# A change to a kernel

A Trainium2 kernel in raw Bass. Each change is traced through the code before it is run; then its result is given, and at the end why.

## The inputs

From the reference program:

~~~python
D_MODEL = 1024
BATCH = 1
SEQ = 512
DEPTH = 1
GRID_W = 64
CTX_LEN = 256
NA_HEADS = 8
NA_HEAD_DIM = 64
NA_WIDTH = NA_HEADS * NA_HEAD_DIM
NA_KH = 8
NA_KW = 16
NA_QB_W = 16
NA_KB_W = NA_QB_W + NA_KW
NA_NCB = GRID_W // NA_QB_W
HG_HEADS = 4
HG_DK = 128
HG_WIDTH = HG_HEADS * HG_DK
HG_CHUNK = 64
MIX_WIDTH = NA_WIDTH + HG_WIDTH
IN_COLS = 3 * NA_WIDTH + 5 * HG_WIDTH
PEER_HEADS = 8
PEER_NKEYS = 128
PEER_EXPERTS = PEER_NKEYS * PEER_NKEYS
PEER_TOPK = 16
PEER_DQ = 256
PEER_BLOCK = 128
N_MOD = 6
EPS = 1e-6
DEPTH_2 = 2
BLOCK = 128
RET_HEADS = 4
RET_DIM = 128
SB_HEADS = 8
SB_DIM = 64
DIFF_HEADS = 8
DIFF_DIM = 64
REL_BUCKETS = 32
REL_MAX_DIST = 128
D_FF = 2816
CONV_W = 3
ALPHA = (2 * DEPTH_2) ** 0.25
BETA = (8 * DEPTH_2) ** -0.25
LN_EPS = 1e-5
ROPE_BASE = 10000.0
RET_W = RET_HEADS * RET_DIM
SB_W = SB_HEADS * SB_DIM
EVEN_IN = 4 * RET_W + 3 * SB_W
EVEN_SPLITS = [RET_W, 2 * RET_W, 3 * RET_W, 4 * RET_W, 4 * RET_W + SB_W, 4 * RET_W + 2 * SB_W]
def setup_inputs(seed=0):
    out = dict(first_inputs(seed))
    for name, value in second_inputs(seed + 1).items():
        if name != "x":
            out[name + "_2"] = value
    return out
def setup_inputs(seed=0):
    import zlib
    import numpy as np
    out = dict(_drawn_inputs(seed))
    spreads = {}
    factors = {'b_mod': 4.555,
     'norm1': 4.495,
     'norm2': 13.128,
     'na_rpb': 8.0,
     'hg_lb': 4.556,
     'hg_norm': 5.717,
     'lam_q1_2': 8.0,
     'lam_k1_2': 8.0,
     'lam_q2_2': 42.44,
     'lam_k2_2': 33.528,
     'subln_g_2': 27.516,
     'conv_b_2': 6.339}
    for name, (base, spread) in spreads.items():
        noise = np.random.default_rng([zlib.crc32(name.encode()), seed]).standard_normal(out[name].shape)
        drawn = base * np.exp(spread * noise) if base else spread * noise
        out[name] = jnp.asarray(drawn.astype(out[name].dtype))
    for name, factor in factors.items():
        out[name] = (out[name] * factor).astype(out[name].dtype)
    return out
~~~

## The kernel

This version passes the check below. Parts that the changes do not touch are left out, as marked.

~~~python
from contextlib import ExitStack
import concourse.bass as bass
import numpy as np
from concourse import mybir
F32 = mybir.dt.float32
F32R = mybir.dt.float32r
U32 = mybir.dt.uint32
U8 = mybir.dt.uint8
ALU = mybir.AluOpType
ACT = mybir.ActivationFunctionType
AX = mybir.AxisListType
P = 128
D = 1024
KT = D // P
S = 512
C = 256
GRID_W, ROWS = 64, 8
NA_HEADS, NA_KH, NA_KW, QB, KB = 8, 8, 16, 16, 32
NCB = GRID_W // QB
# ... lines 20 to 23 left out
PEER_HEADS, NKEYS, TOPK = 8, 128, 16
SLOTS = PEER_HEADS * TOPK
TT = S // P
RET_HEADS, SB_HEADS, DIFF_HEADS = 4, 8, 8
D_FF = 2816
FT = D_FF // P
# ... lines 30 to 34 left out
LN_MIN = 2.0 ** -63
LN_EXP, SILU = "natural_log_exp_and_others", "silu_and_others"
# ... lines 37 to 46 stand in the diff
            ("up0", 2 * FT), ("down0", FT),
            ("dq", 8), ("dk", 8), ("dv", 8), ("out_o", 8), ("up1", 2 * FT), ("down1", FT)]
FIRST, NCHUNK = {}, 0
for _name, _n in SECTIONS:
    FIRST[_name] = NCHUNK
    NCHUNK += _n
COPIES_AFTER, _n = {}, 0
for _c in range(FIRST["q"], FIRST["rq"]):
    if _c < FIRST["q"] + 3:
        _more = 0
# ... lines 57 to 66 stand in the diff
SPLIT_FROM, _n = {}, 0
for _name, _tiles in [("h1", KT), ("hc", KT), ("mix1", KT), ("h2", KT), ("x2", KT), ("mix2", KT), ("x3", KT), ("x4", KT),
                      ("mix3", KT), ("x5", KT)]:
    SPLIT_FROM[_name] = _n
    _n += _tiles
NORM_FROM = {name: KT * j for j, name in enumerate(("h1", "hc", "h2", "x2", "x3", "x4", "x5", "out"))}
# ... lines 73 to 77 left out
for _name, _n in PARAMS:
    PCOL[_name] = (NPAR, _n)
    NPAR += _n
def build(nc, t):
    ctx = ExitStack()
    place = {}
    with ctx:
# ... lines 85 to 93 left out
        def sem(name):
            return ctx.enter_context(nc.semaphore(name))
        RING = sb("RING", [P, NSLOT, BLK * P])
        RHI = sb("RHI", [P, NSLOT, BLK * P], F32R)
        XL, XC = sb("XL", [P, KT, S]), sb("XC", [P, KT, C])
        HL, HC = sb("HL", [P, KT, S]), sb("HC", [P, KT, C])
        AR = sb("AR", [P, 30720])
        PAR = sb("PAR", [P, NPAR])
        IDN, ONES = sb("IDN", [P, P]), sb("ONES", [P, P])
        IDN_R = sb("IDN_R", [P, P], F32R)
        MOD = sb("MOD", [P, 48, 2])
# ... lines 105 to 108 left out
        RLO, HL_R, HC_R, XC_R = (over(n, F32R) for n in ("RING", "HL", "HC", "XC"))
        RHI_F = over("RHI", F32)
        PS = ctx.enter_context(nc.psum_tensor("PS", [P, 8 * 512], F32))
        PEER_UV = nc.dram_tensor("peer_uv", (NKEYS * NKEYS, 2 * D), F32, kind="Internal").ap()
        def bank(b, a=0, n=512):
            return PS[:, b * 512 + a:b * 512 + a + n]
        def ar(a, n):
            return AR[:, a:a + n]
# ... lines 117 to 121 left out
        chunk_used = sem("chunk_used")
# ... lines 123 to 133 left out
        class Steps:
            def __init__(self, eng, s):
                self.eng, self.s, self.n = eng, s, 0
            def done(self, ins):
                ins.then_inc(self.s, 1)
                self.n += 1
# ... lines 140 to 166 left out
        H1S, HCS, H2S = (over_mix, HL_R), (XC_R, HC_R), (parts_at(8192), parts_at(12288))
        MIXS, X2S, X4S = (parts_at(8192), over_mix), (over_mix, HL_R), (parts_at(16384), parts_at(20480))
        XFS = (parts_at(22528), parts_at(26624))
        FACTS = (parts_at(0, FT), parts_at(FT * S, FT))
# ... lines 171 to 175 left out
        FULL = ar(FT * S, FT * S).rearrange("p (a b) -> p a b", a=FT)
# ... lines 177 to 192 left out
        HLF, HCF, XCF = (x[:].rearrange("p k s -> p (k s)") for x in (HL, HC, XC))
# ... lines 194 to 203 left out
        NA_STEPS = NA_HEADS // 2 * NCB
# ... lines 205 to 212 left out
        HT = ar(0, 4096).rearrange("p (a b) -> p a b", a=TT)
        KEYS = ar(4096, 2048).rearrange("p (a b) -> p a b", a=16)
        Q2 = ar(6144, 2048).rearrange("p (a b) -> p a b", a=4)
        SCALL = ar(16384, 2048 * TT).rearrange("p (t a b) -> p t a b", t=TT, a=16)
        SC = [SCALL[:, j] for j in range(TT)]
        SC2 = ar(24576, 2048).rearrange("p (a b) -> p a b", a=16)
        V16 = ar(26624, 256).rearrange("p (a b) -> p a b", a=16)
        I16 = ar(26880, 256).bitcast(U32).rearrange("p (a b) -> p a b", a=16)
        I16F = ar(27136, 256)
        TOP = ar(27392, 128).rearrange("p (a b) -> p a b", a=8)
        POS, POSH, POSL = (ar(27520 + 128 * j, 128).bitcast(U32) for j in range(3))
        POSHF, POSLF, SEL1, SEL2, EXPV = (ar(27904 + 128 * j, 128) for j in range(5))
        SUMV = ar(28544, 8)
        IDX = XCF[:, 0:512].bitcast(U32)
# ... lines 227 to 235 stand in the diff
        DECAY = four(19456)
        PAST, NPAST, NTRI, NONE = (ar(21504 + 128 * j, 128) for j in range(4))
        SDEC = NP_
        RO = EW[:, 0:2048].rearrange("p (a b) -> p a b", a=4)
        RSQ = HLF[:, 0:2048].rearrange("p (a b) -> p a b", a=4)
        RST = HLF[:, 2048:4096].rearrange("p (a b) -> p a b", a=4)
        SBL, SBP = [HLF[:, 0:SBW], EW[:, 0:SBW]], [HLF[:, SBW:2 * SBW], EW[:, SBW:2 * SBW]]
        SBA = [HLF[:, 2 * SBW:3 * SBW], ar(14336, SBW), ar(14336 + SBW, SBW)]
# ... lines 244 to 246 left out
        DQL, DKL = over("AR", F32R, [P, KT, S], 0), over("AR", F32R, [P, KT, S], 4096)
        DK, STRIP = eight(4096), eight(12288)
        DQH = over("AR", F32R, [P, KT, S], 24576)
        DKH = [over("AR", F32R, [P, S], 28672 + S * h)[:] for h in range(4)] + [
# ... lines 251 to 258 left out
        DNM, DRS, DRI = SMALL[:, 0:64], SMALL[:, 64:128], SMALL[:, 128:192]
# ... lines 260 to 283 left out
        ho = {k: sem(f"ho_{k}") for k in ("o", "sq", "sum", "root")}
        wq_evac, ht_full, ht_evac = sem("wq_evacuated"), sem("ht_full"), sem("ht_evacuated")
# ... lines 286 to 291 stand in the diff
        tile_added = sem("tile_added")
        strip_split = sem("strips_split")
# ... lines 294 to 297 left out
        up_sems = {k: sem(f"up_{k}") for k in ("c", "half", "evac", "sg", "full", "high", "act", "down")}
        up = [{"use": l, **up_sems} for l in range(2)]
        df = {k: sem(f"df_{k}") for k in ("lam", "lams", "lame", "late", "s", "max", "exp", "w", "t", "wt", "av", "o",
                                          "squares", "root", "scaled", "scaled_last", "turned")}
        dv_evac = sem("dv_evacuated")
# ... lines 303 to 308 stand in the diff
            sp.dma_start(PAR[:], t["par"]).then_inc(par_in, 16)
            sp.dma_start(XL[:], t["xl"]).then_inc(s_in, 16)
            sp.dma_start(XC[:], t["xc"]).then_inc(s_in, 16)
            sp.dma_start(IDN[:], t["ident"]).then_inc(s_in, 16)
            sp.dma_start(ONES[:], t["ones"]).then_inc(s_in, 16)
            for c in range(FIRST["rq"]):
                if c >= NSLOT:
                    sp.wait_ge(chunk_used, c - NSLOT + 1)
# ... lines 317 to 319 left out
            with sp.Fori(FIRST["rq"] // NSLOT, NCHUNK // NSLOT) as g:
                for j in range(NSLOT):
                    sp.wait_ge(chunk_used, g * NSLOT + (j - NSLOT + 1))
                    sp.dma_start(RING[:, j, :], t["wstream"][g * NSLOT + j]).then_inc(w_landed[j], 16)
            sp.wait_ge(phase, 4 * 17)
            sp.dma_start(t["out"], XL[:]).then_inc(s_out, 16)
            sp.wait_ge(s_out, 16)
# ... lines 327 to 332 stand in the diff
            pool.dma_start(XCF, t["level_masks"]).then_inc(s_hm, 16)
            pool.wait_ge(s_bt, 16)
            for i in range(2 * NA_STEPS):
                pair, b = divmod(i // 2, NCB)
                h = 2 * pair + i % 2
                off = QB * b - KC0[b]
# ... lines 339 to 345 stand in the diff
            pool.wait_ge(s_hm, 16)
            pool.tensor_copy(HM, XCF).then_inc(masks_ready, 1)
            pool.memset(MROWS[2], 0.0).then_inc(phase, 1)
            pool.wait_ge(phase, 4 * 3)
            for d in range(2):
# ... lines 351 to 353 left out
                for y in range(14):
                    m, half = 1 << (y // 2), y % 2
# ... lines 356 to 359 left out
                    lo, hi = slice(0, m), slice(m, 2 * m)
# ... lines 361 to 367 left out
                for n, b in enumerate(HG_BLOCKS):
                    if n in (2, 4):
                        after(pool, s, "qk", 13 if n == 2 else 14, 14)
                    u = slice(4 * b, 4 * b + 4)
# ... lines 372 to 393 stand in the diff
            barrier(pool, 9)
            pool.wait_ge(proj[1], 8)
            pool.wait_ge(s_even, 64)
            rotary(pool, steps, RK, RKR, HCF)
            barrier(pool, 10)
            for src, turned in ((SBQ, SBQ_TURNED), (SBK, SBK_TURNED)):
                for r, to in zip(HALVES, HALVES[::-1]):
                    pool.dma_start(turned[to], src[r]).then_inc(sb_turned, 16)
# ... lines 402 to 405 left out
            for h in range(DBY_POOL):
                pool.wait_ge(df["root"], h + 1)
                for ib in range(TT):
                    o = DO[:, h, P * ib:P * ib + P]
                    ins = pool.tensor_scalar(o, o, DROOT[:, TT * h + ib:TT * h + ib + 1], None, ALU.mult)
                ins.then_inc(df["scaled"], 1)
# ... lines 412 to 414 left out
        def _(pe):
            def split(name, k):
                pe.wait_ge(x_split, SPLIT_FROM[name] + k + 1)
            def parts(c, k):
# ... lines 419 to 425 stand in the diff
                for k in range(KT if together else 0):
                    if lead is not None:
                        lead(k)
                    split(name, k)
                    for i in range(together):
                        mm = three_passes(to(i), parts(c + i, k), tile(xs, k), pe, k == 0, k == KT - 1)
# ... lines 432 to 438 stand in the diff
                    if b >= 3:
                        if isinstance(free, dict):
                            after(pe, free, "res", b - 2, KT)
                        else:
                            pe.wait_ge(free, b - 2)
                    for k in range(KT):
                        mm = three_passes(to(b), parts(c + i, k), tile(xs, k), pe, k == 0, k == KT - 1)
                    if xs2 is not None:
                        for k in range(KT):
# ... lines 448 to 457 stand in the diff
                    pe.wait_ge(free, base)
                for j in range(4):
                    pe.wait_ge(w_split, nth_split(c + j) + 1)
                    for i, (xs, cols) in enumerate(stationary):
# ... lines 462 to 465 left out
                    mm.then_inc(chunk_used, 1)
# ... lines 467 to 488 left out
            def modulation(c, which, b):
# ... lines 490 to 495 left out
                mm.then_inc(chunk_used, len(which))
# ... lines 497 to 501 left out
            main, side = (lambda i: bank(i % 3)), (lambda i: bank(3 + i % 3, 0, C))
# ... lines 503 to 521 left out
            free = proj[0]
# ... lines 523 to 526 left out
                b = tiles(FIRST[name], 4, H1S, "h1", main, free, b, HCS, side)
            b = tiles(FIRST["hq"], 4, H1S, "h1", main, free, b)
            pe.wait_ge(free, b - 4)
            for i in range(10):
                pe.wait_ge(free, b - 2)
# ... lines 532 to 537 left out
                b = tiles(FIRST[name], 4, H1S, "h1", main, free, b, HCS, side)
            b = token_tiles(FIRST["i"], [(H1S, token_columns(n)) for n in range(4)]
                            + [(HCS, token_columns(n)) for n in range(2)], 0, free, b)
            pe.wait_ge(free, b)
# ... lines 542 to 591 left out
            for d in range(2):
# ... lines 593 to 595 left out
                for x in range(16):
                    half = x % 2
# ... lines 598 to 647 left out
            def turn_tokens(i):
                tt, half = divmod(i, 2)
                if i >= 3:
                    pe.wait_ge(ht_evac, i - 2)
                for j in range(4):
# ... lines 653 to 660 stand in the diff
                if q >= 2:
                    pe.wait_ge(pk_sc, q - 1)
                for tt in range(TT):
# ... lines 664 to 681 stand in the diff
            passing(pe, 9)
            keep_clock(5, 13)
            free = proj[1]
            b = 0
            for name in ("rq", "rk", "rg", "sq", "sk"):
                b = tiles(FIRST[name], 4, X2S, "x2", main, free, b)
# ... lines 688 to 702 left out
            def rt_values(t):
                pair, j = divmod(t, TT)
                for y in range(2):
# ... lines 706 to 709 left out
                    pe.matmul(bank(3 + y, P * j, S - P * j), RV[:, j, P * h:P * h + P],
                              SDEC[(2 * t + y) % 4][:, 0:S - P * j], start=(j == 0), stop=(j == TT - 1),
                              skip_group_check=True).then_inc(rt["av"], 1)
# ... lines 713 to 745 left out
            def sb_weights(h):
# ... lines 747 to 750 left out
                def add(bb, at, n, lhs, a):
                    for x in SBS[h % 2]:
                        mm = pe.matmul(bank(b + bb, at, n), lhs, x[:, a:a + n], start=False, stop=True,
                                       skip_group_check=True)
                    return mm
                pe.matmul(bank(b, 0, 512), IDN_R[:], npast.unsqueeze(1).to_broadcast([P, 4, P]), start=False, stop=True,
                          skip_group_check=True)
# ... lines 758 to 794 left out
            def ffn(l):
# ... lines 796 to 810 left out
                c, follow = FIRST[f"down{l}"], mean(ln[2 * l + 1])
# ... lines 812 to 838 left out
            free = proj[2]
# ... lines 840 to 918 left out
        def _(act):
            steps = Steps(act, act_step)
            def chunk(c):
                act.wait_ge(chunk_used, c + 1)
# ... lines 923 to 934 left out
            def scale(s, gain, shift, to):
# ... lines 936 to 962 left out
            for k in range(KT):
                act.wait_ge(ctx_scaled, k + 1)
                act.activation(HC[:, k, :], HC[:, k, :], ACT.Identity, scale=A1[:, k, 1:2],
                               bias=MOD[:, k, 1:2]).then_inc(norm_out, 1)
            barrier(act, 1)
            free = proj[0]
            b = 0
            def done(ins):
                ins.then_inc(free, 1)
            for i in range(4):
                chunk(FIRST["q"] + i)
                done(act.activation(QT[:, i, :].rearrange("p (b r c) -> p r b c", b=NCB, r=ROWS),
                                    bank(b % 3).rearrange("p (r b c) -> p r b c", r=ROWS, b=NCB), ACT.Copy,
                                    scale=0.125))
# ... lines 977 to 1015 left out
            for t in range(NA_STEPS + 2):
                if t >= 2:
                    for x in range(2):
# ... lines 1019 to 1021 left out
                        act.activation(NPT[x], bank(4 + x), ACT.Copy).then_inc(na["pt"], 1)
# ... lines 1023 to 1031 left out
            for d in range(2):
# ... lines 1033 to 1044 left out
                for n in range(6 + 2):
# ... lines 1046 to 1049 left out
                    if n >= 2:
                        b = HG_BLOCKS[n - 2]
                        after(act, s, "kt", n - 1, 6)
                        act.activation(Z[d][:, 512 * b:512 * b + 512], bank(b), ACT.Copy).then_inc(s["kz"], 1)
# ... lines 1054 to 1056 left out
            for h in range(HG_HEADS):
                act.wait_ge(ho["o"], h + 1)
                act.activation(HLF[:, 512 * h:512 * h + 512], bank(h), ACT.Copy)
                act.activation(HLF[:, 2048 + 512 * h:2560 + 512 * h], bank(h), ACT.Square).then_inc(ho["sq"], 1)
# ... lines 1061 to 1063 left out
            evacuate_rows(1, FIRST["mod2"], 6)
            evacuate_rows(2, FIRST["mod2"] + 16, 7)
# ... lines 1066 to 1111 stand in the diff
            free = proj[1]
            b = 0
            for name, dst, func, by in (("rq", RQ, ACT.Copy, 1.0), ("rk", RK, ACT.Copy, 1.0), ("rg", RG, ACT.Silu, 1.0),
                                        ("sq", SBQ, ACT.Copy, 0.125), ("sk", SBK, ACT.Copy, 1.0)):
                for i in range(4):
                    chunk(FIRST[name] + i)
                    act.activation(dst[:, i, :], bank(b % 3), func, scale=by).then_inc(free, 1)
                    b += 1
            for name, dst, first in (("rv", RV, 4), ("sv", SV, 0)):
                chunk(FIRST[name] + 3)
                for i in range(TT):
                    act.activation(dst[:, i, :], bank(first + i), ACT.Copy).then_inc(free, 1)
            barrier(act, 10)
            act.preload_act_table_set(LN_EXP)
            for h in range(RET_HEADS):
                act.wait_ge(rt["av"], 2 * TT * (h // 2) + 2 * TT - 1 + h % 2)
                act.activation(RO[:, h, :], bank(3 + h % 2), ACT.Copy).then_inc(rt["o"], 1)
# ... lines 1129 to 1161 left out
            def ffn(l):
                u, cw, cb = up[l], PCOL["conv_w"][0] + 3 * 2 * FT * l, PCOL["conv_b"][0] + 2 * FT * l
                c0 = FIRST[f"up{l}"]
                def pair(g, j):
                    for x in (2 * j, 2 * j + 1):
                        act.wait_ge(chunk_used, g * BLK + (c0 + x + 1))
                        if x == 2 * j:
                            act.wait_ge(u["act"], g * 4 + (FT * l + j + 1))
                        act.activation(HL[:, x, :], bank(x % 4), ACT.Identity,
                                       scale=PAR[:, bass.ds(g * BLK + (cw + 2 * 2 * FT + x), 1)],
# ... lines 1172 to 1185 left out
            free = proj[2]
            b = 0
            for x in range(2):
                chunk(FIRST["dv"] + 4 * x + 3)
                for i in range(TT):
                    act.activation(DV[:, i, 512 * x:512 * x + 512], bank(4 - 4 * x + i), ACT.Copy).then_inc(dv_evac, 1)
# ... lines 1192 to 1198 left out
            for i in range(n_df + 4):
# ... lines 1200 to 1208 left out
                if 2 <= i < n_df + 2:
# ... lines 1210 to 1214 left out
                    act.activation(DWT[k % 2][:, 0:n], bank(4 + k % 2, 0, n), ACT.Copy).then_inc(df["wt"], 1)
                if i >= 4:
                    k = i - 4
                    act.wait_ge(df["av"], k + 1)
                    act.activation(DO[:, k // TT, P * (k % TT):P * (k % TT) + P], bank(6 + k % 2, 0, P), ACT.Copy,
                                   scale=DRI[:, 2 * k:2 * k + 1]).then_inc(df["o"], 1)
# ... lines 1221 to 1229 left out
        def _(dve):
            steps = Steps(dve, dve_step)
            def split_chunk(c, g=0, per=0):
                hi, lo, x = (r[:, c % NSLOT, :] for r in (RHI, RLO, RING))
                n = nth_split(c)
                dve.wait_ge(w_landed[c % NSLOT], g * (16 * per // NSLOT) + 16 * (c // NSLOT + 1))
                dve.tensor_copy(hi, x).then_inc(w_high, 1)
                dve.wait_ge(w_high, g * per + (n + 1))
                dve.tensor_tensor(lo, x, hi.bitcast(F32), ALU.subtract).then_inc(w_split, 1)
            ahead = NSLOT - 1
# ... lines 1240 to 1338 left out
            for d in range(2):
# ... lines 1340 to 1356 left out
                for y in range(14):
                    m, a = 1 << (y // 2), 1024 * (y % 2)
                    view = lambda x: x[:, a:a + 1024].rearrange("p (n m) -> p n m", m=2 * m)
                    lo, hi = slice(0, m), slice(m, 2 * m)
# ... lines 1361 to 1401 left out
            for k in range(KT):
                if k + ahead < KT:
                    split_chunk(FIRST["out"] + k + ahead)
                dve.wait_ge(chunk_used, FIRST["out"] + k + 1)
                dve.scalar_tensor_tensor(XL[:, k, :], bank(k % 3), MOD[:, 16 + k, 0:1], XL[:, k, :], ALU.mult,
                                         ALU.add).then_inc(n2["res"], 1)
            first_chunks("wq")
            normed(n2, "h2", HL, H2S)
            barrier(dve, 7)
# ... lines 1411 to 1423 stand in the diff
                    steps.done(dve.max(V16[:, q, 0:8], sc[:, q, :]))
                    between(q % 2)
# ... lines 1426 to 1447 stand in the diff
                vv = V16.rearrange("p (h x) k -> p h x k", x=2)[:, h0:h1]
                grid = [P, h1 - h0, TOPK, TOPK]
                steps.done(dve.tensor_tensor(cand[:, h0:h1].rearrange("p h (a b) -> p h a b", a=TOPK),
# ... lines 1451 to 1453 left out
                pos = POS.rearrange("p (h k) -> p h k", h=PEER_HEADS)
                for h in heads:
                    steps.done(dve.max(TOP[:, h, 0:8], cand[:, h, :]))
                    between(h % 2)
# ... lines 1458 to 1476 stand in the diff
                steps.wait()
                steps.done(dve.tensor_copy(POSHF[:, cols], POSH[:, cols]))
# ... lines 1479 to 1481 left out
                keys = I16F.rearrange("p (h x a) -> p h x a", x=2, a=TOPK)[:, h0:h1]
                for e, rank in ((eq, POSHF), (eq2, POSLF)):
# ... lines 1484 to 1492 left out
                for e, sel in ((eq, SEL1), (eq2, SEL2)):
# ... lines 1494 to 1496 left out
                one = slice(SLOTS * tt + lo, SLOTS * tt + hi)
# ... lines 1498 to 1503 stand in the diff
                steps.wait()
                steps.done(dve.reciprocal(total, total))
                steps.wait()
                dve.tensor_tensor(GATE[:, one].rearrange("p (h k) -> p h k", k=TOPK), by_head(EXPV),
# ... lines 1508 to 1526 stand in the diff
                if k == KT - 1:
# ... lines 1528 to 1537 stand in the diff
            add_tile(TT - 1, lambda k, ins: ins.then_inc(nf["res"], 1))
# ... lines 1539 to 1541 left out
            chunks("rq", ahead)
# ... lines 1543 to 1601 left out
            def mix_out(name, s, *norm):
                c = FIRST[name]
                residual(s, c, KT, ahead, lambda k: k, lambda k: dve.wait_ge(chunk_used, c + k + 1), *norm)
            def ffn(l, *norm):
                u, cw, c0 = up[l], PCOL["conv_w"][0] + 3 * 2 * FT * l, FIRST[f"up{l}"]
                def pair(g, j):
                    for x in (2 * j, 2 * j + 1):
                        split_chunk(c0 + x + ahead, g, BLK)
                        dve.wait_ge(u["c"], g * BLK + (2 * FT * l + x + 1))
                        dve.scalar_tensor_tensor(HL[:, x, 1:S], bank(x % 4, 0, S - 1),
                                                 PAR[:, bass.ds(g * BLK + (cw + 2 * FT + x), 1)], HL[:, x, 1:S],
                                                 ALU.mult, ALU.add).then_inc(u["half"], 1)
                        dve.wait_ge(u["half"], g * BLK + (2 * FT * l + x + 1))
# ... lines 1615 to 1618 left out
                    hi, lo, x = (f[:, bass.ds(g * 4 + j, 1), :].rearrange("p a s -> p (a s)") for f in FACTS + (FULL,))
                    dve.tensor_tensor(x, HL[:, 2 * j, :], HL[:, 2 * j + 1, :], ALU.mult).then_inc(u["full"], 1)
                    dve.wait_ge(u["full"], g * 4 + (FT * l + j + 1))
                    dve.tensor_copy(hi, x).then_inc(u["high"], 1)
                    dve.wait_ge(u["high"], g * 4 + (FT * l + j + 1))
                    dve.tensor_tensor(lo, x, hi.bitcast(F32), ALU.subtract).then_inc(u["act"], 1)
# ... lines 1625 to 1629 left out
                def ready(k):
                    last = FT * k + FT - 1
                    if last % BLK == BLK - 1:
                        dve.wait_ge(chunk_used, FIRST[f"down{l}"] + last // BLK + 1)
                    else:
                        tiles = [(FT * n + FT - 1) % BLK != BLK - 1 for n in range(KT)]
# ... lines 1636 to 1644 left out
            for c in range(16):
# ... lines 1646 to 1650 left out
                else:
                    hi, lo = (DKH[h], DKL[:, h, :]) if c >= 8 else (DQH[:, h, :], DQL[:, h, :])
# ... lines 1653 to 1694 left out
                    split_tile(DK[:, h, :], DKH[h], DKL[:, h, :], df["late"])
# ... lines 1696 to 1820 left out
~~~

## The check

Each version is built for the chip and then run in the instruction-level simulator with its race detector on. The run must end, and the outputs must be finite and agree with the reference within bounds. A version can fail by a data race, a semaphore race, a deadlock, NaN or inf, wrong values, a read of memory that it has not written, or a refusal by the build. The simulator fills memory that was never written with NaN and refuses most reads of bytes that still belong to an earlier tile.

## Change 1, to the kernel above

~~~diff
--- before.py
+++ after.py
@@ -37,10 +37,12 @@
 BLK = 8
 NSLOT = 4
 NROW = 8
-PARTS = [(0, 0, SLOTS // 2), (0, SLOTS // 2, SLOTS)] + [(j, 0, SLOTS) for j in range(1, TT)]
-EXP_AT = [24, 88] + [SLOTS * j + 56 for j in range(1, TT - 1)]
+PARTS = [(0, 16 * a, 16 * b) for a, b in ((0, 1), (1, 2), (2, 4), (4, 8))] + [(j, 0, SLOTS) for j in range(1, TT)]
+EXP_AT = [0, 0, 18, 44] + [SLOTS * j + 56 for j in range(TT - 1)]
+EARLY, EARLY_IN_WQ, EARLY_FROM = 24, 18, 6
 COPY_ROWS = 256
 COPIES = 2 * NKEYS * NKEYS // COPY_ROWS
+POOL_COPIES = NA_HEADS // 2 * NCB + 12
 SECTIONS = [("mod1", 16), ("q", 4), ("k", 4), ("v", 4), ("hq", 4), ("zf", 4), ("zb", 4), ("i", 4), ("g", 4),
             ("mod2", 24), ("mod3", 8), ("out", 8), ("wq", 16),
             ("rq", 4), ("rk", 4), ("rg", 4), ("sq", 4), ("sk", 4), ("rv", 4), ("sv", 4), ("out_e", 8),
@@ -57,10 +59,10 @@
     elif _c < FIRST["mod2"]:
         _more = 2 if _c % 2 == 0 or _c % 3 == 0 else 1
     else:
-        _more = 2 if _c % 4 == 0 and _c < FIRST["out"] else 1
+        _more = 2 if _c % 4 == 0 and _c < FIRST["out"] else int(_c < FIRST["wq"] + 4)
     COPIES_AFTER[_c] = range(_n, _n + _more)
     _n += _more
-assert _n + NA_HEADS // 2 * NCB == COPIES
+assert _n + POOL_COPIES == COPIES
 WHOLE = [(FIRST[_name], dict(SECTIONS)[_name]) for _name in ("mod1", "mod2", "mod3")]
 def nth_split(c):
     return c - sum(n for first, n in WHOLE if first < c)
@@ -227,9 +229,12 @@
         GATE, RAW, GA = XCF[:, 512:1024], XCF[:, 1024:1536], XCF[:, 1536:2048]
         ROWS_UV = [ar(4096 + 2 * D * j, 2 * D) for j in range(6)] + [
             RHI_F[:, 2 * j:2 * j + 2, :].rearrange("p a b -> p (a b)") for j in range(2)]
+        SC2_FIRST = HCF[:, 0:1024].rearrange("p (a b) -> p a b", a=8)
         WEIGHT = HCF[:, 1152:1664]
+        EARLY_ROWS = [ar(28672, 2 * D), ar(24576, 2 * D), HLF[:, 0:2 * D], HLF[:, 2 * D:4 * D]]
+        NEARLY = len(EARLY_ROWS)
         NSCALED = 6
-        SCALED = [HLF[:, D * j:D * j + D] for j in range(4)] + [ar(28672 + D * j, D) for j in range(2)]
+        SCALED = [ar(28672 + D * j, D) for j in range(2)] + [HLF[:, D * j:D * j + D] for j in range(4)]
         four = lambda a: ar(a, 2048).rearrange("p (a b) -> p a b", a=4)
         RQ, RK, RG, SBQ, SBK, RV, SV, RQR, RKR = (four(2048 * j) for j in range(9))
         COS, SIN = ar(18432, 512), ar(18944, 512)
@@ -286,6 +291,7 @@
         pk_s, pk_sc, pk_top, pk_exp, pk_idx = (sem(f"pk_{k}") for k in ("s", "sc", "top", "exp", "idx"))
         uv_copied, uv_copied_late = sem("peer_uv_copied"), sem("peer_uv_copied_late")
         row_landed = [sem(f"row_landed{j}") for j in range(NROW)]
+        early_landed = [sem(f"early_row_landed{j}") for j in range(NEARLY)]
         dotted = sem("rows_dotted")
         gelu, weight_ready, gate_ready = sem("gelu"), sem("weight_ready"), sem("gate_ready")
         row_scaled, scaled_used = sem("row_scaled"), sem("scaled_row_used")
@@ -303,6 +309,16 @@
         def copy_rows(eng, i, done):
             rows, x = slice(COPY_ROWS * (i // 2), COPY_ROWS * (i // 2 + 1)), i % 2
             eng.dma_start(PEER_UV[rows, D * x:D * x + D], t[("peer_u", "peer_v")[x]][rows]).then_inc(done, 16)
+        def row(n):
+            return EARLY_ROWS[n % NEARLY] if n < EARLY else ROWS_UV[n % NROW]
+        def row_signal(n):
+            if n < EARLY:
+                return early_landed[n % NEARLY], 16 * (n // NEARLY + 1)
+            return row_landed[n % NROW], 16 * ((n - EARLY) // NROW + 1)
+        def scaled_row(n):
+            return row(n)[:, D:2 * D] if n < EARLY else SCALED[n % NSCALED]
+        def sum_bank(tt, k):
+            return bank(4 - 2 * (tt % 2) + k // 4, P * (k % 4), P)
         nc_block = ctx.enter_context(nc.Block())
         @nc_block.sync
         def _(sp):
@@ -327,6 +343,7 @@
         @nc_block.gpsimd
         def _(pool):
             steps = Steps(pool, pool_step)
+            late = iter(range(COPIES - POOL_COPIES, COPIES))
             barrier(pool, 1)
             pool.dma_start(BT, t["na_bias"]).then_inc(s_bt, 16)
             barrier(pool, 2)
@@ -339,7 +356,9 @@
                 if i >= 4:
                     pool.wait_ge(na["s"], i - 3)
                 if i % 2 == 0:
-                    copy_rows(pool, COPIES - 1 - i // 2, uv_copied_late)
+                    copy_rows(pool, next(late), uv_copied_late)
+                if i % 8 == 3:
+                    copy_rows(pool, next(late), uv_copied_late)
                 pool.tensor_tensor(NBM[i % 4].rearrange("p (k j) -> p k j", k=NA_KH), BT[:, h, :, QB - off:QB - off + KB],
                                    par("na_mask")[:, KB * b:KB * b + KB].unsqueeze(1).to_broadcast([P, NA_KH, KB]),
                                    ALU.add).then_inc(na["bias"], 1)
@@ -372,22 +391,32 @@
                     pool.tensor_tensor(eu[:, u], bu[:, u, last:last + 1].to_broadcast([P, 4, P]), bu[:, u],
                                        ALU.subtract).then_inc(s["d"], 1)
                 barrier(pool, 4 + d)
+            for _ in range(4):
+                copy_rows(pool, next(late), uv_copied_late)
             barrier(pool, 6)
             pool.dma_start(KEYS, t["keys"]).then_inc(s_keys, 16)
+            pool.wait_ge(chunk_used, FIRST["out"] + KT)
+            for i in late:
+                copy_rows(pool, i, uv_copied_late)
             barrier(pool, 7)
-            pool.wait_ge(uv_copied, 16 * (COPIES - NA_STEPS))
-            pool.wait_ge(uv_copied_late, 16 * NA_STEPS)
-            pool.wait_ge(chunk_used, FIRST["wq"] + 16)
-            pool.wait_ge(pk_s, 16)
+            pool.wait_ge(uv_copied, 16 * (COPIES - POOL_COPIES))
+            pool.wait_ge(uv_copied_late, 16 * POOL_COPIES)
             for i, (tt, lo, hi) in enumerate(PARTS):
                 pool.wait_ge(pk_idx, i + 1)
                 for j in range(lo, hi):
                     n = SLOTS * tt + j
-                    if n >= NROW:
+                    if n == 2:
+                        pool.wait_ge(ht_full, 2 * TT)
+                    if n == EARLY:
+                        pool.wait_ge(chunk_used, FIRST["wq"] + 16)
+                        pool.wait_ge(pk_s, 16)
+                    if NEARLY <= n < EARLY:
+                        pool.wait_ge(scaled_used, n - NEARLY + 1)
+                    if n >= EARLY + NROW:
                         pool.wait_ge(row_scaled, n - NROW + 1)
-                    pool.indirect_dma_start(ROWS_UV[n % NROW], None, PEER_UV,
+                    pool.indirect_dma_start(row(n), None, PEER_UV,
                                             bass.IndirectOffsetOnAxis(ap=IDX[:, n:n + 1], axis=0)
-                                            ).then_inc(row_landed[n % NROW], 16)
+                                            ).then_inc(row_signal(n)[0], 16)
             barrier(pool, 8)
             for dst, name in ((COS, "cos"), (SIN, "sin"), (ar(19456, 2048), "decay"), (ar(21504, 512), "sb_masks")):
                 pool.dma_start(dst, t[name]).then_inc(s_even, 16)
@@ -419,7 +448,7 @@
                 return part(RHI, c, P * k, P), part(RLO, c, P * k, P)
             def tile(xs, k, cols=slice(None)):
                 return [x[:, k, cols] for x in xs]
-            def tiles(c, n, xs, name, to, free, base=0, xs2=None, to2=None, follow=None, lead=None):
+            def tiles(c, n, xs, name, to, free, base=0, xs2=None, to2=None, follow=None, lead=None, lag=2):
                 together = 3 if base == 0 else 0
                 if together:
                     pe.wait_ge(w_split, nth_split(c + together - 1) + 1)
@@ -432,7 +461,8 @@
                         if k == KT - 1:
                             mm.then_inc(chunk_used, 1)
                 if together and follow is not None:
-                    follow(0)
+                    for i in range(together - lag):
+                        follow(i)
                 for i in range(together, n):
                     pe.wait_ge(w_split, nth_split(c + i) + 1)
                     b = base + i
@@ -448,10 +478,10 @@
                             mm = three_passes(to2(b), parts(c + i, k), tile(xs2, k), pe, k == 0, k == KT - 1)
                     mm.then_inc(chunk_used, 1)
                     if follow is not None and i >= 2:
-                        follow(i - 2)
+                        follow(i - lag)
                 if follow is not None:
-                    follow(n - 2)
-                    follow(n - 1)
+                    for i in range(n - lag, n):
+                        follow(i)
                 return base + n
             def token_tiles(c, stationary, first, free, base):
                 if free is not None:
@@ -653,8 +683,8 @@
                     mm = pe.transpose(bank(3 + i % 3, P * j, P), HL[:, 4 * half + j, P * tt:P * tt + P], IDN[:])
                 mm.then_inc(ht_full, 1)
             def key_scores(q):
-                if q < 2 * TT:
-                    turn_tokens(q)
+                for i in range(2 * q, 2 * q + 2) if q < TT else ():
+                    turn_tokens(i)
                 if q == 0:
                     pe.wait_ge(s_keys, 16)
                 pe.wait_ge(wq_evac, q + 1)
@@ -664,18 +694,24 @@
                     mm = pe.matmul(bank(6 + q % 2, P * tt, P), Q2[:, q % 4, P * tt:P * tt + P], KEYS[:, q, :], start=True,
                                    stop=True)
                 mm.then_inc(pk_s, 1)
-            tiles(FIRST["wq"], 16, H2S, "h2", main, wq_evac, follow=key_scores)
-            for tt in range(TT):
-                if tt >= 2:
-                    pe.wait_ge(tile_added, tt - 1)
-                for j in range(SLOTS):
-                    n = SLOTS * tt + j
-                    pe.wait_ge(row_scaled, n + 1)
-                    for k in range(KT):
-                        mm = pe.matmul(bank(2 * (tt % 2) + k // 4, P * (k % 4), P), SCALED[n % NSCALED][:, P * k:P * k + P],
-                                       IDN[:], start=(j == 0 and k % 4 == 0), stop=(j == SLOTS - 1), is_transpose=True,
-                                       skip_group_check=True)
-                    mm.then_inc(scaled_used, 1)
+                a = 2 * (q - EARLY_FROM)
+                for n in range(a, a + 2) if 0 <= a < EARLY_IN_WQ else ():
+                    add_slot(n)
+            def add_slot(n):
+                tt, j = divmod(n, SLOTS)
+                if n == 0:
+                    pe.wait_ge(ht_evac, 2 * TT)
+                pe.wait_ge(row_scaled, n + 1)
+                for k in range(KT):
+                    mm = pe.matmul(sum_bank(tt, k), scaled_row(n)[:, P * k:P * k + P], IDN[:],
+                                   start=(j == 0 and k % 4 == 0), stop=(j == SLOTS - 1), is_transpose=True,
+                                   skip_group_check=True)
+                mm.then_inc(scaled_used, 1)
+            tiles(FIRST["wq"], 16, H2S, "h2", main, wq_evac, follow=key_scores, lag=1)
+            for n in range(EARLY_IN_WQ, SLOTS * TT):
+                if n % SLOTS == 0 and n >= 2 * SLOTS:
+                    pe.wait_ge(tile_added, n // SLOTS - 1)
+                add_slot(n)
             barrier(pe, 8)
             for k in range(KT):
                 rms(nf)(k)
@@ -1066,46 +1102,53 @@
             barrier(act, 6)
             rms(n2, lambda k: A2[:, k:k + 1], lambda k: MOD[:, 24 + k, 0:1], HL)
             barrier(act, 7)
-            for i in range(16 + 2):
-                if i < 16:
-                    chunk(FIRST["wq"] + i)
-                    if i >= 4:
-                        act.wait_ge(pk_s, i - 3)
-                    act.activation(Q2[:, i % 4, :], bank(i % 3), ACT.Copy).then_inc(wq_evac, 1)
-                if i >= 2:
-                    q = i - 2
-                    if q < 2 * TT:
-                        tt, half = divmod(q, 2)
-                        act.wait_ge(ht_full, q + 1)
-                        act.activation(HT[:, tt, 512 * half:512 * half + 512], bank(3 + q % 3), ACT.Copy).then_inc(ht_evac, 1)
-                    act.wait_ge(pk_s, q + 1)
-                    act.activation(SCALL[:, :, q, :], bank(6 + q % 2).rearrange("p (t b) -> p t b", t=TT),
-                                   ACT.Copy).then_inc(pk_sc, 1)
             def top_exp(i):
                 lo, hi = PARTS[i][1:]
                 act.wait_ge(pk_top, i + 1)
                 act.activation(EXPV[:, lo:hi], EXPV[:, lo:hi], ACT.Exp).then_inc(pk_exp, 1)
-            top_exp(0)
-            for tt in range(TT):
-                for j in range(0, SLOTS, 2):
-                    n = SLOTS * tt + j
-                    if n in EXP_AT:
-                        top_exp(EXP_AT.index(n) + 1)
-                    for i, (tile_of, lo, hi) in enumerate(PARTS):
-                        if (tt, j) == (tile_of, lo):
-                            act.wait_ge(gate_ready, i + 1)
-                    act.wait_ge(dotted, n + 2)
-                    act.activation(GA[:, n:n + 2], RAW[:, n:n + 2], ACT.Gelu).then_inc(gelu, 1)
-                    act.wait_ge(gelu, n // 2 + 1)
-                    for x in range(2):
-                        act.activation(WEIGHT[:, n + x:n + x + 1], GA[:, n + x:n + x + 1], ACT.Copy,
-                                       scale=GATE[:, n + x:n + x + 1]).then_inc(weight_ready, 1)
-                    for x in range(2):
-                        act.wait_ge(weight_ready, n + x + 1)
-                        if n + x >= NSCALED:
-                            act.wait_ge(scaled_used, n + x - NSCALED + 1)
-                        act.activation(SCALED[(n + x) % NSCALED], ROWS_UV[(n + x) % NROW][:, D:2 * D], ACT.Copy,
-                                       scale=WEIGHT[:, n + x:n + x + 1]).then_inc(row_scaled, 1)
+            def scores_out(q):
+                for i in range(2 * q, 2 * q + 2) if q < TT else ():
+                    tt, half = divmod(i, 2)
+                    act.wait_ge(ht_full, i + 1)
+                    act.activation(HT[:, tt, 512 * half:512 * half + 512], bank(3 + i % 3), ACT.Copy).then_inc(ht_evac, 1)
+                act.wait_ge(pk_s, q + 1)
+                act.activation(SCALL[:, :, q, :], bank(6 + q % 2).rearrange("p (t b) -> p t b", t=TT),
+                               ACT.Copy).then_inc(pk_sc, 1)
+            def scale_pair(n):
+                for i, (tt, lo, hi) in enumerate(PARTS):
+                    if n == SLOTS * tt + lo:
+                        act.wait_ge(gate_ready, i + 1)
+                act.wait_ge(dotted, n + 2)
+                act.activation(GA[:, n:n + 2], RAW[:, n:n + 2], ACT.Gelu).then_inc(gelu, 1)
+                act.wait_ge(gelu, n // 2 + 1)
+                for x in range(2):
+                    act.activation(WEIGHT[:, n + x:n + x + 1], GA[:, n + x:n + x + 1], ACT.Copy,
+                                   scale=GATE[:, n + x:n + x + 1]).then_inc(weight_ready, 1)
+                for x in range(2):
+                    act.wait_ge(weight_ready, n + x + 1)
+                    if EARLY <= n < EARLY + NSCALED:
+                        act.wait_ge(scaled_used, EARLY if x or n > EARLY else EARLY - 1)
+                    elif n >= EARLY:
+                        act.wait_ge(scaled_used, n + x - NSCALED + 1)
+                    act.activation(scaled_row(n + x), row(n + x)[:, D:2 * D], ACT.Copy,
+                                   scale=WEIGHT[:, n + x:n + x + 1]).then_inc(row_scaled, 1)
+            for i in range(16):
+                chunk(FIRST["wq"] + i)
+                if i >= 4:
+                    act.wait_ge(pk_s, i - 3)
+                act.activation(Q2[:, i % 4, :], bank(i % 3), ACT.Copy).then_inc(wq_evac, 1)
+                for q in range(max(i - 1, 0) if i > 2 else 0, i if i >= 2 else 0):
+                    scores_out(q)
+                if i in (3, 5):
+                    top_exp(i // 2 - 1)
+                a = 2 * (i - EARLY_FROM)
+                if 0 <= a < EARLY_IN_WQ:
+                    scale_pair(a)
+            scores_out(15)
+            for n in range(EARLY_IN_WQ, SLOTS * TT, 2):
+                if n in EXP_AT:
+                    top_exp(EXP_AT.index(n))
+                scale_pair(n)
             barrier(act, 8)
             rms(nf, lambda k: par("norm_f")[:, k:k + 1], lambda k: 0.0, XL)
             barrier(act, 9)
@@ -1411,13 +1454,16 @@
             dots_made = [0]
             def dots(k):
                 for n in range(dots_made[0], dots_made[0] + k):
-                    dve.wait_ge(row_landed[n % NROW], 16 * (n // NROW + 1))
-                    u = ROWS_UV[n % NROW][:, 0:D]
+                    dve.wait_ge(*row_signal(n))
+                    u = row(n)[:, 0:D]
                     dve.scalar_tensor_tensor(u, u, 1.0, HT[:, n // SLOTS, :], ALU.mult, ALU.mult,
                                              accum_out=RAW[:, n:n + 1]).then_inc(dotted, 1)
                 dots_made[0] += k
+            def dots_to(n):
+                dots(max(n - dots_made[0], 0))
             def first_keys(tt, queries, between):
                 sc = SC[tt]
+                sc2 = (lambda q: SC2_FIRST[:, q % 8, :]) if tt == 0 else (lambda q: SC2[:, q, :])
                 for q in queries:
                     if tt == 0:
                         dve.wait_ge(pk_sc, q + 1)
@@ -1426,22 +1472,24 @@
                 steps.wait()
                 for q in queries:
                     dve.max_index(I16[:, q, 0:8], V16[:, q, 0:8], sc[:, q, :])
-                    steps.done(dve.match_replace(SC2[:, q, :], V16[:, q, 0:8], sc[:, q, :], -3.0e38))
+                    steps.done(dve.match_replace(sc2(q), V16[:, q, 0:8], sc[:, q, :], -3.0e38))
                     between(q % 2)
                 steps.wait()
                 for q in queries:
-                    steps.done(dve.max(V16[:, q, 8:16], SC2[:, q, :]))
+                    steps.done(dve.max(V16[:, q, 8:16], sc2(q)))
                     between(q % 2)
                 steps.wait()
                 for q in queries:
-                    steps.done(dve.max_index(I16[:, q, 8:16], V16[:, q, 8:16], SC2[:, q, :]))
+                    steps.done(dve.max_index(I16[:, q, 8:16], V16[:, q, 8:16], sc2(q)))
                     between(q % 2)
                 steps.wait()
             def best_pairs(i, between):
                 tt, lo, hi = PARTS[i]
                 h0, h1, n = lo // TOPK, hi // TOPK, hi - lo
-                cand, cand2 = (x.rearrange("p (h x) b -> p h (x b)", x=2) for x in (SC[tt], SC2))
-                eq, eq2 = (x[:, h0:h1].rearrange("p h k -> p (h k)") for x in (cand, cand2))
+                cand, cand2 = (x.rearrange("p (h x) b -> p h (x b)", x=2) for x in (SC[tt], SC2 if tt else SC2_FIRST))
+                second = h0 if tt else h0 % 4
+                cand2 = cand2[:, second:second + h1 - h0]
+                eq, eq2 = (x.rearrange("p h k -> p (h k)") for x in (cand[:, h0:h1], cand2))
                 heads, cols = range(h0, h1), slice(lo, hi)
                 both = slice(2 * lo, 2 * hi)
                 steps.done(dve.tensor_copy(I16F[:, both], I16.rearrange("p a b -> p (a b)")[:, both]))
@@ -1458,19 +1506,20 @@
                 steps.wait()
                 for h in heads:
                     dve.max_index(pos[:, h, 0:8], TOP[:, h, 0:8], cand[:, h, :])
-                    steps.done(dve.match_replace(cand2[:, h, :], TOP[:, h, 0:8], cand[:, h, :], -3.0e38))
+                    steps.done(dve.match_replace(cand2[:, h - h0, :], TOP[:, h, 0:8], cand[:, h, :], -3.0e38))
                     between(1)
                 steps.wait()
                 for h in heads:
-                    steps.done(dve.max(TOP[:, h, 8:16], cand2[:, h, :]))
+                    steps.done(dve.max(TOP[:, h, 8:16], cand2[:, h - h0, :]))
                     between(h % 2)
                 steps.wait()
                 for h in heads:
-                    steps.done(dve.max_index(pos[:, h, 8:16], TOP[:, h, 8:16], cand2[:, h, :]))
+                    steps.done(dve.max_index(pos[:, h, 8:16], TOP[:, h, 8:16], cand2[:, h - h0, :]))
                     between(h % 2)
                 by_head = lambda x: x[:, cols].rearrange("p (h k) -> p h k", k=TOPK)
                 dve.tensor_tensor(by_head(EXPV), TOP[:, h0:h1], TOP[:, h0:h1, 0:1].to_broadcast([P, h1 - h0, TOPK]),
                                   ALU.subtract).then_inc(pk_top, 1)
+                print("top", i, dots_made)
                 steps.wait()
                 steps.done(dve.tensor_scalar(POSH[:, cols], POS[:, cols], 4, None, ALU.logical_shift_right))
                 steps.done(dve.tensor_scalar(POSL[:, cols], POS[:, cols], 15, None, ALU.bitwise_and))
@@ -1498,6 +1547,7 @@
                 dve.scalar_tensor_tensor(IDX[:, one], SEL1[:, cols], float(NKEYS), SEL2[:, cols], ALU.mult,
                                          ALU.add).then_inc(pk_idx, 1)
                 between(2)
+                dots_to(EXP_AT[i])
                 dve.wait_ge(pk_exp, i + 1)
                 total = SUMV[:, h0:h1]
                 steps.done(dve.tensor_reduce(total, by_head(EXPV), AX.X, ALU.add))
@@ -1508,19 +1558,30 @@
                                   total.unsqueeze(2).to_broadcast([P, h1 - h0, TOPK]), ALU.mult).then_inc(gate_ready, 1)
             def nothing(k):
                 pass
-            for c in range(ahead, 16):
+            def up_to(n):
+                return lambda k: dots(max(min(k, n - dots_made[0]), 0))
+            split_chunk(FIRST["wq"] + ahead)
+            first_keys(0, range(2), nothing)
+            split_chunk(FIRST["wq"] + ahead + 1)
+            best_pairs(0, nothing)
+            for c in range(ahead + 2, 16):
+                if c == 10:
+                    dve.wait_ge(ht_evac, 2 * TT)
+                dots_to(2 * (c - 9))
                 split_chunk(FIRST["wq"] + c)
+                if c == 8:
+                    best_pairs(1, nothing)
                 if c >= 6:
-                    first_keys(0, [c - 6], nothing)
-            best_pairs(0, nothing)
-            dve.wait_ge(ht_evac, 2 * TT)
-            first_keys(0, range(10, 16), dots)
-            best_pairs(1, dots)
+                    first_keys(0, [c - 4] if c < 8 else [c - 5] if c > 8 else [], nothing)
+            dots_to(14)
+            best_pairs(2, up_to(16))
+            first_keys(0, range(11, 16), dots)
+            best_pairs(3, dots)
             def add_tile(tt, done):
                 dve.wait_ge(scaled_used, SLOTS * (tt + 1))
                 for k in range(KT):
                     x = XL[:, k, P * tt:P * tt + P]
-                    ins = dve.scalar_tensor_tensor(x, bank(2 * (tt % 2) + k // 4, P * (k % 4), P), MOD[:, 40 + k, 0:1], x,
+                    ins = dve.scalar_tensor_tensor(x, sum_bank(tt, k), MOD[:, 40 + k, 0:1], x,
                                                    ALU.mult, ALU.add)
                     done(k, ins)
             def whole_tile(k, ins):
@@ -1528,10 +1589,12 @@
                     ins.then_inc(tile_added, 1)
             for tt in range(TT):
                 if tt + 1 < TT:
+                    if tt == 0:
+                        dve.wait_ge(scaled_used, EARLY)
                     first_keys(tt + 1, range(16), dots)
                     if tt >= 1:
                         add_tile(tt - 1, whole_tile)
-                    best_pairs(tt + 2, dots)
+                    best_pairs(tt + 4, dots)
                 dots(SLOTS * (tt + 1) - dots_made[0])
             add_tile(TT - 2, whole_tile)
             barrier(dve, 8)
~~~

### Trace

1. The diff, hunk by hunk.
 - Constants: `PARTS` grows to seven parts (0:16, 16:32, 32:64, 64:128 of tile 0, then tiles 1 to 3). `EXP_AT` becomes [0, 0, 18, 44, 56, 184, 312]. `EARLY`=24, `EARLY_IN_WQ`=18, `EARLY_FROM`=6 and `POOL_COPIES`=28 are new.
 - `COPIES_AFTER`: no copies from chunk wq+4 on.
 - Buffers: `SC2_FIRST` in HCF 0:1024, `EARLY_ROWS` in AR 28672, AR 24576 and both halves of HLF, and `SCALED` reordered.
 - Semaphores: four `early_landed`. Helpers: `row`, `row_signal`, `scaled_row`, `sum_bank` (banks 4,5 or 2,3).
 - Pool: 12 more copies, new gather waits.
 - PE: `lag` in `tiles`, two token turns per `key_scores`, `add_slot` interleaved.
 - ACT: loop split into `scores_out` and `scale_pair`, new places for `top_exp`.
 - DVE: `dots_to`, `sc2`, `cand2` slices, a `print`, new schedule, `best_pairs(tt + 4)`.

2. Copies. COPIES = 2*16384/256 = 128. The passing assert gave 112 to SP and 16 to Pool. SP loses one for each of 12 wq chunks: 100. Pool issues 16 (`i % 2 == 0`), 4 (i = 3, 11, 19, 27), 4 after the HG loop, and `for i in late` the last 4. The waits 16*100 and 16*28 are full totals, as the Trainium skill's DMA page requires of completion counts. Closed.

3. Is `tiles` unchanged for its other callers? With lag=2, `range(together - lag)` gives follow(0), i=3 gives follow(1), and the end gives n-2 and n-1: as before. With lag=1 the calls are 0, 1, then 2 after tile 3, up to 14 after tile 15, then 15. Each comes once.

4. PSUM. wq uses banks 0 to 2, turned tokens 3 to 5, scores 6 and 7. The first sum, for tile 0, goes to banks 4 and 5 only after `pe.wait_ge(ht_evac, 2 * TT)`. Tile 1 uses 2 and 3; bank 2's last wq user, tile 14, is evacuated before `key_scores(14)` passes its `wq_evac` wait. Tile 2 at n=256 waits `tile_added` 1. A start flag clears only its own bank, by the PSUM page of the Trainium skill, so interleaved matmuls elsewhere leave the sum's bits alone. Closed.

5. Early rows. Row buffers 2 and 3 overlay HLF, still read by the turns; n=2 waits `ht_full` 8. Buffer 1 is SC2, unused for tile 0 now, and DVE waits `scaled_used` 24 before tile 1's keys. Reuse at n=4 waits `scaled_used` 1, n=23 waits 20. At n=24, ROWS_UV[0] (KEYS) waits wq's last chunk and `pk_s` 16. Signals: n=24 gives row_landed[0] at 16; n=32 gives 32. These agree on both sides through `row_signal`.

6. SCALED handover. n=24 writes AR 28672, last used by row 20; the wait for 23 covers it. n=25 waits 24, n=26 to 29 wait 24 and write HLF buffers of rows 22 and 23. From n=30 the wait is n-5. Closed.

7. SC2_FIRST. Keys run 0,1 / 2 (c=6) / 3 (c=7) / 4 (c=9) to 10 (c=15), then 11 to 15 in slots 3 to 7. `second` is 0, 1, 2, 0 for the four parts, with 1, 1, 2 and 4 heads, inside the four-head view. Each part's keys precede it. Its other users in HC are partly in left-out lines.

8. Deadlock in the wq section? At c=10 DVE makes dots 0,1 from rows that, past the copy waits of step 2, need `pk_idx` 1. ACT's i=6 then runs `scale_pair(0)`, PE's follow(6) adds slots 0,1, and Pool gathers 4,5 for c=12. Middle trip, ACT i=10: `scale_pair(8)` needs dotted 10, made by c=14, whose gathers 8,9 need `scaled_used` 6, met by follow(8). Last trip, i=14: `scale_pair(16)` needs dotted 18, supplied by `dots_to(EXP_AT[2])` = 18. Before it, `top_exp(0)` at i=3 and `top_exp(1)` at i=5 need only keys 0 to 3. After the loop ACT reaches n=18, `top_exp(2)`, and `pk_top` 3 is already posted. This section drains.

9. Part 3. From 18 dots, `first_keys(0, range(11, 16), dots)` adds 3 per loop, four loops: 30. The printed calls in `best_pairs(3)` before `pk_top` add 2+4+2+2: 40. ACT stops at n=44 for `pk_top` 4 with 44 rows scaled, which permits gathers up to n=51. Printed counts fit. Then `dots_to(EXP_AT[3])` guarantees at least 44 dots before the `pk_exp` 4 wait. This part therefore gets through on the printed counts.

10. Part 4, tile 1's keys. Does ACT's stop at n=56 leave DVE enough rows? ACT runs:
 `if n in EXP_AT: top_exp(EXP_AT.index(n))`
 With n=56 the index is 4, so ACT does `act.wait_ge(pk_top, 5)` before `scale_pair(56)`. At that point row_scaled can be at most 56.
 `pk_top` reaches 5 only inside `best_pairs(4, dots)`, which DVE issues after `first_keys(1, range(16), dots)`.
 That call starts with at least 44 dots made. Each of its four loops calls `between(q % 2)` for q = 0..15: 8 dots per loop, 32 in all. So it must reach at least dot 75 (count 76) before `best_pairs(4)` begins.

11. Can dot 64 land? DVE waits `dve.wait_ge(*row_signal(64))` = row_landed[0] at 16*((64-24)//8+1) = 96. Pool issues gather 64 after:
 `if n >= EARLY + NROW: pool.wait_ge(row_scaled, n - NROW + 1)`
 which is row_scaled 57. The 57th increment is from scaling row 56, in `scale_pair(56)`, behind `pk_top` 5. DVE's queue is in order, so it cannot skip the dot to post `pk_top`. The cycle is DVE dot 64 -> Pool gather 64 -> ACT row 56 -> `pk_top` 5 -> DVE after dot 64.
 Is there a cap on `dots`? `up_to(16)` caps only part 2; here the bare `dots` is passed and it loops over `range(dots_made[0], dots_made[0] + k)` with no bound. Nothing breaks the cycle.

12. Cross-check with the later tiles and the old constants. For tile 2, DVE starts at 128, adds 32 and the printed 4+8+4+4 = 20 before `pk_top`: 180, while ACT stops at 184 and gathers go up to 191, so 184 fits on the printed counts. The old tile 1 value was 88, allowing gathers up to 95, and DVE then started tile 1's keys much earlier in the dots. With 56, keys and pairs would need a start near 0 to 12, but `dots_to(44)` forces at least 44. The discrepancy is real, not a miscount. Left-out `between` calls can only raise the count.

13. Weighing. Copies, banks, row reuse and key slots close on printed waits. HC's unseen users remain an unproven place for an earlier race. The cycle of step 11 is certain on every schedule, since it follows from program order and counts. The forecast is a stop during tile 1's keys: DVE, Pool, ACT and PE wait for ever.

Verdict before the run: it deadlocks (chance of passing: 3 in 100).

### Result

The version deadlocked.

~~~text
DeadlockException: Deadlock detected!
simulate(): machine quiescent with 57 timeline(s) still parked — deadlock:
  core 0 I-16950: parked on SemWait { wait: SyncWait { sync_type: semaphore, id: 186, ant_name: Some("pk_top"), wait_mode: sem_ge_imm, wait_value: Some(5), wait_reg: None }, receive_overhead_ns: 8 }
  core 0 I-21949: parked on SemWait { wait: SyncWait { sync_type: semaphore, id: 191, ant_name: Some("row_landed0"), wait_mode: sem_ge_imm, wait_value: Some(96), wait_reg: None }, receive_overhead_ns: 7 }
[cut]
~~~

## Trying a fix

Step 11 found this cycle: `pk_top` 5 is ACT's stop at n=56, and `row_landed0` 96 is DVE's wait for dot 64. The message is cut there. `EXP_AT[4]` must move later: the old 88 plus the 18 dots now made before the same call sequence gives 106.

~~~diff
--- before.py
+++ after.py
@@ -39,5 +39,5 @@
 NROW = 8
 PARTS = [(0, 16 * a, 16 * b) for a, b in ((0, 1), (1, 2), (2, 4), (4, 8))] + [(j, 0, SLOTS) for j in range(1, TT)]
-EXP_AT = [0, 0, 18, 44] + [SLOTS * j + 56 for j in range(TT - 1)]
+EXP_AT = [0, 0, 18, 44, 106] + [SLOTS * j + 56 for j in range(1, TT - 1)]
 EARLY, EARLY_IN_WQ, EARLY_FROM = 24, 18, 6
 COPY_ROWS = 256
~~~

With ACT stopping at 106, gathers reach row 113, so DVE may make 114 dots before `pk_top` 5. The passing version allowed 96 from a start 18 lower, so the bound carries over. Entries 184 and 312 keep their values and parts. Left-out `between` calls might still push DVE past dot 127 before `pk_idx` 5, and a race in tile 1 could have been hidden. Both look less likely than a pass. Chance of passing: 83 in 100.

The patched version passed the check.

The run confirms that a stop at 106 lets tile 1's keys and pairs finish, and that neither a race nor a dot beyond 127 before `pk_idx` 5 stops the version; it was not run on a chip. The patch cures the cycle by moving ACT's stop, and takes back none of the early rows, copies or slots. The left-out lines the forecast worried about caused no failure. Capping `dots` at 64 until `pk_top` 5 is posted is another place to mend; that was not run.

## Why change 1 failed

The rule comes from the code: a wait must not stand ahead of the only work that lets it be met. Before the change ACT stopped at 88, and DVE had made 0 dots when it began the last keys and pairs of tile 0, which lead into tile 1's; that kept tile 1 within the ring. The Trainium skill's TensorE page makes ScalarE and VectorE queues strict FIFO, so neither engine can step past its wait and a chip would hang too; not run.

The trace in hindsight. Steps 10 and 11 decided it. Recounts also hold for 30 and 40 dots in part 3, and for 180 against a stop of 184 in tile 2. The result settles that the run gets beyond the wq section and part 3. The left-out `between` calls could only raise the counts, as step 12 says. The doubt of step 7 about other users of HC rested on left-out lines; the deadlock message did not settle it, but the patched version passed the check with `SC2_FIRST` unchanged.

To carry over. When a change moves where one in-order engine stops for another's result, count the buffered rows the producer must consume before it posts that result. Compare that, from the producer's new starting count, with the rows scaled at the stop plus the ring depth, for every part.
